# A change to a kernel

A Trainium2 kernel in raw Bass for eight cores. Each change is traced through the code before it is run; then its result is given, and at the end why.

## The inputs

From the reference program:

~~~python
D_MODEL = 1024
BATCH = 1
SEQ = 1024
DEPTH = 1
N_MEM = 256
EPS = 1e-5
Q_BLOCK = 128
NEG = -1e30
DIFF_HEADS = 8
DIFF_HD = 64
DIFF_W = DIFF_HEADS * 2 * DIFF_HD
DIL_GROUPS = ((128, 1), (512, 4), (2048, 16))
DIL_HEADS = 4
DIL_HD = 128
DIL_W = len(DIL_GROUPS) * DIL_HEADS * DIL_HD
DIL_OUT = DIL_HEADS * DIL_HD
X_HEADS = 4
X_HD = D_MODEL // X_HEADS
D_FF = 2816
CONV_W = 3
IN_SIZES = (DIFF_W, DIFF_W, DIFF_W, DIL_W, DIL_W, DIL_W, 2 * D_MODEL)
N_IN = sum(IN_SIZES)
SPLIT_POINTS = tuple(sum(IN_SIZES[:i + 1]) for i in range(len(IN_SIZES) - 1))
kernel_name = "hybrid_diff_dilated_gated_block"
_drawn_inputs = setup_inputs
def setup_inputs(seed: int = 0) -> dict:
    key = jax.random.key(seed)
    ks = jax.random.split(key, 24)
    f32 = jnp.float32
    def w(k, fan_in, fan_out):
        return jax.random.normal(k, (DEPTH, fan_in, fan_out), f32) * fan_in ** -0.5
    def gain(k, shape):
        return 1.0 + 0.02 * jax.random.normal(k, shape, f32)
    return {
        "x": jax.random.normal(ks[0], (BATCH, SEQ, D_MODEL), f32),
        "mem": jax.random.normal(ks[1], (BATCH, N_MEM, D_MODEL), f32),
        "mix_norm_g": gain(ks[2], (DEPTH, D_MODEL)),
        "w_in": w(ks[3], D_MODEL, N_IN),
        "b_gate": 0.02 * jax.random.normal(ks[4], (DEPTH, 2 * D_MODEL), f32),
        "lam_q1": 0.1 * jax.random.normal(ks[5], (DEPTH, DIFF_HD), f32),
        "lam_k1": 0.1 * jax.random.normal(ks[6], (DEPTH, DIFF_HD), f32),
        "lam_q2": 0.1 * jax.random.normal(ks[7], (DEPTH, DIFF_HD), f32),
        "lam_k2": 0.1 * jax.random.normal(ks[8], (DEPTH, DIFF_HD), f32),
        "diff_subln_g": gain(ks[9], (DEPTH, 2 * DIFF_HD)),
        "w_branch_diff": w(ks[10], DIFF_W, D_MODEL),
        "w_branch_dil": w(ks[11], DIL_OUT, D_MODEL),
        "w_out": w(ks[12], D_MODEL, D_MODEL),
        "cross_norm_g": gain(ks[13], (DEPTH, D_MODEL)),
        "mem_norm_g": gain(ks[14], (DEPTH, D_MODEL)),
        "w_cq": w(ks[15], D_MODEL, D_MODEL),
        "w_ckv": w(ks[16], D_MODEL, 2 * D_MODEL),
        "w_co": w(ks[17], D_MODEL, D_MODEL),
        "ffn_norm_g": gain(ks[18], (DEPTH, D_MODEL)),
        "w_up": w(ks[19], D_MODEL, 2 * D_FF),
        "conv_w": jax.random.normal(ks[20], (DEPTH, CONV_W, D_FF), f32) * CONV_W ** -0.5,
        "conv_b": 0.02 * jax.random.normal(ks[21], (DEPTH, D_FF), f32),
        "w_down": w(ks[22], D_FF, D_MODEL),
        "final_norm_g": gain(ks[23], (D_MODEL,)),
    }
def setup_inputs(seed=0):
    import zlib
    import numpy as np
    out = dict(_drawn_inputs(seed))
    spreads = {}
    factors = {'mix_norm_g': 3.422,
     'b_gate': 8.0,
     'lam_q1': 8.0,
     'lam_k2': 3.228,
     'diff_subln_g': 5.628,
     'cross_norm_g': 8.0,
     'mem_norm_g': 8.0,
     'ffn_norm_g': 3.913,
     'conv_b': 5.384,
     'final_norm_g': 2.907}
    for name, (base, spread) in spreads.items():
        noise = np.random.default_rng([zlib.crc32(name.encode()), seed]).standard_normal(out[name].shape)
        drawn = base * np.exp(spread * noise) if base else spread * noise
        out[name] = __import__('jax').numpy.asarray(drawn.astype(out[name].dtype))
    for name, factor in factors.items():
        out[name] = (out[name] * factor).astype(out[name].dtype)
    return out
~~~

## The kernel

This version passes the check below. Parts that the changes do not touch are left out, as marked.

~~~python
import math
from contextlib import ExitStack
import numpy as np
import concourse.bass as bass
from concourse import mybir
ALU = mybir.AluOpType
ACT = mybir.ActivationFunctionType
AX_X = mybir.AxisListType.X
F32 = mybir.dt.float32
F32R = mybir.dt.float32r
CORES = 8
P = 128
D = 1024
S = 1024
MEM = 256
EPS = 1e-5
NK = D // P
HALF = 512
OWN = S // CORES
HALO = 2
Q = HALO + OWN
POS_Q = S - Q
POS_OWN = S - OWN
NB = S // P
# ... lines 25 to 27 left out
X_H = 4
FF_T = 2816 // P
# ... lines 30 to 40 left out
KEPT_KEYS = DIL_H * DIL_KEYS_1
W_MEM = 0
W_DIL = W_MEM + 2 * NK
W_DIFF = W_DIL + 9 * DIL_H
# ... lines 45 to 47 left out
W_BR_DIFF = W_BR_DIL + NK // 2
W_OUT = W_BR_DIFF + NK
W_CQ = W_OUT + NK
# ... lines 51 to 64 stand in the diff
RAW = 5
SPLIT = 4
TAIL_RAW = 16
TAIL_FREE = (4, 5, 7, 9, 14, 15)
TAIL_SLOTS = TAIL_FREE + tuple(i for i in range(TAIL_RAW) if i not in TAIL_FREE)
DOWN_SPLIT = 4
PAIRS = 6
# ... lines 72 to 84 left out
def ring_order():
    order = [("w", n) for n in range(W_DIL)]
# ... lines 87 to 98 left out
RING = ring_order()
RING_AT = {key: i for i, key in enumerate(RING)}
C_MIX, C_CROSS, C_MEM, C_FFN = (NK * i for i in range(4))
# ... lines 102 to 113 left out
STAGED = 4
# ... lines 115 to 122 left out
def plan():
    fill, turned, done = {}, {}, {}
    def project(key, tile=None):
        fill[key] = len(fill)
        if tile is not None:
            done[tile] = len(fill)
# ... lines 129 to 152 left out
    for key in (("p1", 0), ("p1", 1), ("ph1",), ("pt", 0), ("pt", 1), ("pt", 2), ("ph", 2), ("pt", 3), ("ph", 3)):
# ... lines 154 to 177 left out
    for name, first in (("br_diff", W_BR_DIFF), ("out", W_OUT), ("cq", W_CQ), ("co", W_CO)):
        for v in range(NK // 2):
            done[first + 2 * v] = len(fill) + 1
            project((name, v), first + 2 * v + 1)
            if name == "cq" and v >= 2:
                g = v - 2
                if g:
                    cross_outputs(0)
                project(("xs", g))
# ... lines 187 to 197 stand in the diff
        turn(("o", h - 1))
    for i in range(2):
        turn(("a", h, i))
    if h % 2:
        turn(("o", h))
FILL, TURN, DONE = plan()
def turn_banks():
    bank, before, last = {}, {}, {}
    for key, i in TURN.items():
        bank[key] = 0 if key[0] == "kt" else i % 2
        before[key] = last.get(bank[key])
        last[bank[key]] = key
    return bank, before
# ... lines 211 to 218 stand in the diff
    mv_dram = nc.dram_tensor("mem_values", [P, 2 * D], F32, kind="Internal").ap()
    xt_dram = nc.dram_tensor("x_by_token", [NK, P, S], F32, kind="Internal").ap()
    with ExitStack() as ctx:
        def sb(name, shape, dt=F32, scope=ctx):
            return scope.enter_context(nc.sbuf_tensor(name, shape, dt))
        def sem(name):
            return ctx.enter_context(nc.semaphore(name))
        ps = ctx.enter_context(nc.psum_tensor("ps", [P, 8, HALF], F32))
        SC, TB, STAT = 2, 6, 7
        idn = sb("idn", [P, P])
        ones = sb("ones", [P, 2])
        neg_half = sb("neg_half", [P, 16])
        col = sb("col", [P, C_ALL])
        small = sb("small", [P, 64])
# ... lines 233 to 236 left out
        lam_dot, lam_exp = small[:, 2:4], small[:, 4:6]
# ... lines 238 to 240 left out
        own_stats = small[:, 21:23]
        neg_all, den_all, own_weight = (small[:, at:at + 1] for at in (18, 19, 20))
        sign = small[:, 25:26]
        slope = dl_small[:, 0:1]
        dl_mx, dl_m = dl_small[:, 1:11], dl_small[:, 11:16]
# ... lines 246 to 251 stand in the diff
                return [sb(p[0], p[1], p[2] if len(p) > 2 else F32, scope) for p in parts]
        ATTN = 16632
        early = (("attn", [P, ATTN]), ("raw", [P, RAW, NK, P]), ("w_hi", [P, SPLIT, NK, P], F32R),
# ... lines 255 to 277 left out
        _, qp_hi, qp_lo = phase(("gap6", [P, 10352]), ("qp_hi", [P, 2, 5, P], F32R), ("qp_lo", [P, 2, 5, P], F32R))
# ... lines 279 to 286 left out
        _, wk = phase(("gap7", [P, ATTN + RAW * D]), ("wk", [P, 2, DIL_H, NK, P]))
# ... lines 288 to 294 left out
        _, mn_f = phase(("gap0", [P, 10 * S]), ("mn_f", [P, NK, MEM]))
# ... lines 296 to 298 left out
        _, k_rows = phase(("gap3", [P, to_keys + KEPT_KEYS]), ("k_rows", [P, KEPT_KEYS]))
        _, x_more = phase(("gap2", [P, to_keys]), ("x_more", [P, 2, S]))
# ... lines 301 to 303 left out
        _, gates = phase(("gap4", [P, to_keys]), ("gates", [P, 2 * NK, Q]))
        mem_x = view(4 * S, NK * MEM).rearrange("p (k m) -> p k m", k=NK)
        mem_k = view(6 * S, NK * MEM).rearrange("p (k m) -> p k m", k=NK)
        mem_v = view(8 * S, 2 * D).rearrange("p (j e) -> p j e", j=2)
        o_flat = o_all[:, :, :].rearrange("p a b -> p (a b)")
        _, mem_sqs = phase(("gap8", [P, ATTN + RAW * D + 2 * SPLIT * D + 2 * NK * S - NK * MEM]), ("mem_sqs", [P, NK, MEM]))
        _, xt_st = phase(("gap9", [P, ATTN + RAW * D]), ("xt_st", [P, STAGED, NB, P]))
# ... lines 311 to 317 stand in the diff
                ("qpad", [P, NK, 32]), ("px", [P, X_H, MEM]), ("pxh", [P, MEM]), ("pxT", [P, 2, X_H, Q]),
# ... lines 319 to 327 stand in the diff
        w_in = [sem(f"w_in{i}") for i in range(RAW)]
        tail_in = [sem(f"tail_in{i}") for i in range(TAIL_RAW)]
        w_rounded, w_rounded_act, w_ready = (
            sem(n) for n in ("w_rounded", "w_rounded_act", "w_ready"))
        k_rounded, k_ready, q_rounded = (sem(n) for n in ("k_rounded", "k_ready", "q_rounded"))
        wk_first, wk_in = sem("wk_first"), [sem(f"wk_in{i}") for i in range(2)]
        xt_full, xt_free = sem("xt_full"), sem("xt_free")
        xt_out = [sem(f"xt_out{i}") for i in range(STAGED)]
        qp_rounded, s_done, s_taken, qpad_zero, own_row = (sem(n) for n in ("qp_rounded", "s_done", "s_taken", "qpad_zero", "own_row"))
        u_full, u_free = sem("u_full"), sem("u_free")
        pj_ready, pj_free = sem("pj_ready"), sem("pj_free")
        pair_free = sem("pair_free")
        tb_full, tb_free = sem("tb_full"), sem("tb_free")
        mem_sq, mem_sum, mem_ss, mem_stat, mem_spread = (
            sem("mem_" + n) for n in ("sq", "sum", "ss", "stat", "spread"))
        mem_in = [sem(f"mem_in{i}") for i in range(3)]
        w_first = [sem(f"w_first{i}") for i in range(HALVED)]
        mem_rows, mem_scaled = sem("mem_rows"), sem("mem_scaled")
        mem_out, mem_back = sem("mem_out"), sem("mem_back")
        x_in = [sem(f"x_in{i}") for i in range(NK)]
# ... lines 348 to 354 stand in the diff
            sem("dl_" + n) for n in ("s", "sum", "max", "neg", "exp", "rec", "prob", "zero"))
        df_s, df_max, df_hstat, df_neg, df_exp, df_rec, df_coef, df_scaled, df_comb, df_halo, df_turned = (
            sem("df_" + n) for n in ("s", "max", "hstat", "neg", "exp", "rec", "coef", "scaled", "comb", "halo", "turned"))
        gate_ok, sub_halo, sub_sq, sub_ss, sub_ms, sub_root, sub_spread, sub_ok = (
            sem(n) for n in ("gate_ok", "sub_halo", "sub_sq", "sub_ss", "sub_ms", "sub_root", "sub_spread", "sub_ok"))
# ... lines 360 to 370 stand in the diff
        block = ctx.enter_context(nc.Block())
        def bank(b, n=HALF):
            return ps[:, b, 0:n]
        def banks(b, n):
            return ps[:, b:b + -(-n // HALF), :].rearrange("p b n -> p (b n)")[:, 0:n]
        def pj_bank(key):
            return FILL[key] % MEM_BANKS if key[0] in ("mk", "mv") else (FILL[key] + 1) % 2
        def pj(key, n, rows=P):
            return ps[0:rows, pj_bank(key), 0:n]
# ... lines 380 to 388 stand in the diff
            return raw[:, RING_AT["w", n] % RAW] if n < W_TAIL else tail_raw[:, TAIL_SLOTS[(n - W_TAIL) % TAIL_RAW]]
        def down_tile(f):
            return raw_tile(FF_TILE["down", f]).rearrange("p k e -> p (k e)")
        def arrived(i):
            return w_in[i % RAW], 16 * (i // RAW + 1)
        def x_block(b):
            return raw[:, RING_AT["x", b] % RAW]
        def turned_x(k):
            return TB - 2 * (k % 2)
        def by_block(ap):
            return ap.rearrange("p (i c r) -> p r c i", c=2, r=4)
        def loaded(n):
# ... lines 401 to 406 stand in the diff
            if by_act(i):
                return w_rounded_act, i + 1
            return w_rounded, sum(not by_act(j) for j in range(i + 1))
# ... lines 410 to 415 left out
        def over(ap, n):
            return ap.unsqueeze(1).to_broadcast([P, n, ap.shape[-1]])
        @block.sync
        def _(sp):
            def fill_ring(i):
                kind, n = RING[i]
# ... lines 422 to 436 left out
                sp.dma_start(raw[:, i % RAW], source).then_inc(w_in[i % RAW], 16)
            def load(n):
                if n < W_TAIL + len(TAIL_FREE):
                    sp.wait_ge(tb_full, TURN["do", DIL_H - 1] + 1)
                    sp.wait_ge(diff_table, 2)
                elif n < W_TAIL + TAIL_RAW:
# ... lines 443 to 448 stand in the diff
                sp.dma_start(raw_tile(n), w_stream[n]).then_inc(s, 16)
            def load_keys(g):
# ... lines 451 to 513 left out
            for i in range(to_own + DIL_H - 1, len(RING)):
                fill_ring(i)
                ahead = i - RING_AT["w", W_DIFF + 12]
# ... lines 517 to 536 left out
        def _(pool):
# ... lines 538 to 549 left out
            def root(means, mean_ok, value, signal):
                pool.wait_ge(mean_ok, value)
                pool.tensor_tensor(means, means, neg_half[0:means.shape[0], 0:means.shape[-1]],
                                   ALU.pow).then_inc(signal, 1)
# ... lines 554 to 610 left out
                if i == SPLIT_NO[dil_tile("k", 0, DIL_H - 1)]:
                    clear_queries()
                    dil_tables()
# ... lines 614 to 627 stand in the diff
            def wait_bank(key):
                if key[0] in ("mk", "mv"):
                    if FILL[key] >= MEM_BANKS:
                        pe.wait_ge(pj_free, FILL[key] - MEM_BANKS + 1)
                else:
                    pe.wait_ge(pj_free, FILL[key] - 1)
            def project(key, n, hi, lo, cols, between=()):
                place = SPLIT_NO[n] % SPLIT
                out_ap = pj(key, cols.stop - cols.start)
                if key[-1] == 0:
                    pe.wait_ge(*ready(SPLIT_NO[n]))
                wait_bank(key)
                for k in range(NK):
                    pe.matmul(out_ap, w_hi[:, place, k, :], hi[:, k, cols], start=(k == 0), stop=False)
                    pe.matmul(out_ap, w_hi[:, place, k, :], lo[:, k, cols], start=False, stop=False)
                    last = pe.matmul(out_ap, w_lo[:, place, k, :], hi[:, k, cols], start=False, stop=(k == NK - 1))
                    if between and 1 <= k <= STEPS:
                        between.pop(0)()
                last.then_inc(pj_ready, 1)
# ... lines 647 to 663 left out
            def token_sums(b, squares, tiles, size):
                for c, first in enumerate(tiles):
                    for k in range(len(squares)):
                        tokens = first if isinstance(first, slice) else slice(first, first + size)
                        last = pe.matmul(ps[0:size, b, c:c + 1], squares[k][:, tokens], ones[:, 0:1],
                                         start=(k == 0), stop=(k == len(squares) - 1))
                return last
# ... lines 671 to 750 left out
            def project_window(key, n):
# ... lines 752 to 754 left out
                for k in range(NK):
                    out_ap = pj(key, DIL_KEYS_1)
# ... lines 757 to 783 left out
            def scores(n):
# ... lines 785 to 787 left out
                for r in range(4):
                    out_ap = ps[:, SC + 2 * g + r // 2, r % 2 * 256:(r % 2 + 1) * 256]
# ... lines 790 to 840 left out
            def dil_out(h):
# ... lines 842 to 844 left out
                out_ap = bank(tb(key), Q)
# ... lines 846 to 962 left out
            for j in range(2 * NK):
# ... lines 964 to 978 left out
                if j == GATES_EARLY + 6:
                    pe.wait_ge(sub_root, 1)
                    for h in range(DIFF_H):
                        for t, first in enumerate(Q_TILES):
                            last = spread(SC + h // 3, sub_rt[:, 2 * h + t:2 * h + t + 1], (h % 3) * Q + first, Q_TILE)
# ... lines 984 to 995 stand in the diff
                    pe.wait_ge(*loaded(n))
                    for k in range(NK):
                        if gated is not None and j == 0:
                            gated(k)
                        last = pe.matmul(ps[:, pair_bank(key), j * Q:(j + 1) * Q], raw_tile(n)[:, k, :], source[:, k, :],
                                         start=(k == 0), stop=(k == NK - 1))
# ... lines 1002 to 1008 stand in the diff
                    last = spread(TB, st_rt[i][:, t:t + 1], first, Q_TILE)
                last.then_inc(st_spread, 1)
            for v in range(NK // 2):
                key = ("br_dil", v)
                wait_pair(key)
                pe.wait_ge(*loaded(W_BR_DIL + v))
# ... lines 1015 to 1043 left out
            def cross_turns(g):
                heads = (2 * g, 2 * g + 1)
# ... lines 1046 to 1079 left out
            for v in range(NK // 2):
                project_pair(("cq", v), (W_CQ + 2 * v, W_CQ + 2 * v + 1), xg,
                             None if v else lambda k: pe.wait_ge(xg_ok, k + 1))
# ... lines 1083 to 1094 left out
                if v == NK // 2 - 1:
                    cross_turns(1)
                cross_out(v, 0)
# ... lines 1098 to 1107 stand in the diff
                        own_spread(1)
                if kind == "down":
                    if f == 0:
                        for k in range(NK):
                            pe.matmul(ps[:, 4 + k // 4, (k % 4) * P:(k % 4 + 1) * P], x_own[:, k, HALO:Q], idn[:, :],
                                      start=(k % 4 == 0), stop=False, skip_group_check=True)
                    pe.wait_ge(d_ready, f + 1)
                    pe.wait_ge(m_ready, f + 1)
# ... lines 1116 to 1127 left out
        def _(dve):
# ... lines 1129 to 1168 left out
            for n in range(2 * NK):
                if n <= NK // 2:
                    dve.wait_ge(pj_ready, FILL["mk", n] + 1)
                    dve.tensor_copy(mem_k[:, n, :], pj(("mk", n), MEM)).then_inc(pj_free, 1)
# ... lines 1173 to 1191 left out
                if n == NK:
                    first = mem_k[:, 0:NK // 2 + 1, :]
# ... lines 1194 to 1206 left out
            for h, (key, at) in enumerate(K_ROWS):
                dve.wait_ge(pj_ready, FILL[key] + 1)
                dve.tensor_tensor(k_rows[:, at].rearrange("p (b i) -> p b i", b=NB), pj(key, DIL_KEYS_1).rearrange("p (b i) -> p b i", b=NB),
                                  rstd_window[:, :, 94:], ALU.mult).then_inc(pj_free, 1)
            def take_query(g, h):
                key, queries = ("dq", g, h), dl_q[:, g - 1, h, :]
                dve.wait_ge(pj_ready, FILL[key] + 1)
# ... lines 1214 to 1217 left out
                take_query(1, h)
            take_query(2, 0)
            dve.wait_ge(lam_in, 16)
# ... lines 1221 to 1239 stand in the diff
                for half in range(2):
                    if half and between is not None:
                        between()
                    key = ("qp", n, half)
                    heads = slice(64 * half, 64 * half + 64)
# ... lines 1245 to 1250 left out
                    dve.tensor_tensor(lo[:, 4].rearrange("p (h i) -> p h i", h=2)[:, :, 0:HALO], rows[:, :, 0:HALO],
                                      hi[:, 4].rearrange("p (h i) -> p h i", h=2)[:, :, 0:HALO], ALU.subtract).then_inc(pj_free, 1)
# ... lines 1253 to 1335 left out
            def take_weighed(r):
                halo = 8 if r >= 2 else 0
                for q in range(4):
# ... lines 1339 to 1343 left out
                    for c in range(2):
                        for j in range(2):
                            at = c * (192 + halo) + 32 * j
                            out_ap = dl_u[1][:, k, :, HALO:Q].rearrange("p k h (i s r) -> p r s k h i", s=4, r=4)[:, r, c + 2 * j]
# ... lines 1348 to 1353 left out
                    out_ap = dl_u[0][:, k, :, HALO:Q].rearrange("p k h (i r) -> p r k h i", r=4)[:, r]
# ... lines 1355 to 1452 left out
            def take_two(key, out_ap, other, op):
                dve.wait_ge(pj_ready, FILL[key] + 1)
                dve.tensor_tensor(out_ap, two(key), other, op).then_inc(pair_free, 1)
# ... lines 1456 to 1475 left out
            dve.tensor_scalar(rstd[:, 0, :], bank(TB, Q), X_SCALE, None, ALU.mult).then_inc(st_scaled, 1)
            dve.wait_ge(st_scaled, 1)
            def query(v):
                key = ("cq", v)
                take_two(key, qx[:, 2 * v:2 * v + 2, :], over(rstd[:, 0, :], 2), ALU.mult)
                dve.wait_ge(pair_free, pair_no(key) + 1)
                dve.wait_ge(const_ok, 4 + DIL_H)
                dve.tensor_copy(qpad[:, 2 * v:2 * v + 2, 0:HALO], qx[:, 2 * v:2 * v + 2, 0:HALO]).then_inc(qpad_ok, 1)
            def cross_max(g):
                key = ("xs", g)
                scores = ps[:, pair_bank(key), 0:2 * MEM].rearrange("p (h m) -> p h m", h=2)
# ... lines 1487 to 1494 stand in the diff
                dve.reciprocal(x_rd[:, heads], x_den[:, heads]).then_inc(pair_free, 1)
                dve.wait_ge(pair_free, pair_no(("xs", g)) + 1)
                dve.tensor_tensor(px[:, heads, :], px[:, heads, :], x_rd[:, heads].unsqueeze(2).to_broadcast([P, 2, MEM]),
                                  ALU.mult).then_inc(xs_prob, 1)
            def take_values_of(h):
                dve.wait_ge(pj_ready, FILL["xo", h] + 1)
                dve.tensor_copy(co[:, 2 * h:2 * h + 2, :], two(("xo", h))).then_inc(pair_free, 1)
            def halo_max(g):
                key, rows = ("xh", g), slice(64 * g, 64 * g + 64)
                dve.wait_ge(pj_ready, FILL[key] + 1)
                dve.tensor_reduce(xh_mx[rows], ps[rows, pair_bank(key), 0:MEM], AX_X, ALU.max).then_inc(xh_max, 1)
# ... lines 1506 to 1526 left out
            for v in range(NK // 2):
                k = slice(2 * v, 2 * v + 2)
# ... lines 1529 to 1559 stand in the diff
            dve.tensor_scalar(fin_rt, fin_sum[:, 0:1], fin_sum[:, 1:2], EPS, ALU.add, ALU.add).then_inc(fin_stat, 1)
            dve.wait_ge(gain_in, 16)
            dve.wait_ge(fin_stat, 2)
            for i in range(2):
                cols = slice(i * HALF, (i + 1) * HALF)
# ... lines 1565 to 1567 left out
        def _(act):
            def turn_out(key, out_ap, source):
                act.wait_ge(tb_full, TURN[key] + 1)
                act.activation(out_ap, source, ACT.Copy).then_inc(tb_free, 1)
# ... lines 1572 to 1587 left out
            def split_x(k):
                gain = col[:, C_MIX + k:C_MIX + k + 1]
                act.activation(h_hi[:, k, :].rearrange("p (r c i) -> p r c i", r=4, c=2), by_block(x_slot[k % len(x_slot)]), ACT.Copy,
                               scale=gain).then_inc(x_hi, 1)
# ... lines 1592 to 1607 left out
            for k in range(NK):
                act.wait_ge(mem_in[min(k // 2, 2)], 16)
                act.activation(mn_f[:, k, :], mem_x[:, k, :], ACT.Copy,
                               scale=col[:, C_MEM + k:C_MEM + k + 1]).then_inc(mem_scaled, 1)
# ... lines 1612 to 1669 left out
            def take_far(r):
# ... lines 1671 to 1676 left out
                for c in range(2):
                    scale = x_rt[:, 2 * r + c:2 * r + c + 1]
# ... lines 1679 to 1681 left out
                    last = act.activation(dl_pT[r % 2][:, c, at:at + 64].rearrange("p (s h i) -> p s h i", s=2, h=DIL_H), far, ACT.Copy,
                                          scale=scale)
                last.then_inc(tb_free, 1)
            def take_far_halo(r):
# ... lines 1686 to 1688 left out
                for b, (c, at) in enumerate(((0, 192), (1, 192), (1, 196))):
                    last = act.activation(dl_pT[r % 2][:, c, at:at + DIL_H], blocks[:, b, :, r - 2], ACT.Copy,
                                          scale=x_rt[:, 2 * r + c:2 * r + c + 1])
                last.then_inc(tb_free, 1)
            def dil_out(h):
                key = ("do", h)
                act.wait_ge(tb_full, TURN[key] + 1)
                act.activation(o_all[:, DIFF_H + h, :], bank(tb(key), Q), ACT.Copy).then_inc(tb_free, 1)
            def diff_out(h):
# ... lines 1698 to 1700 left out
                act.activation(o_all[:, h, HALO:Q], bank(tb(key), OWN), ACT.Copy).then_inc(tb_free, 1)
            def diff_copies(h):
                copies = []
                for i in range(2):
                    copies.append(lambda key=("a", h, i), i=i:
                                  turn_out(key, df_aT[:, 4 * i:4 * i + 4, 0:OWN], blocks_of(key, 4)))
                return copies
            def keys_over(copies, keys):
                for key, at in keys:
                    for copy in copies[:STEPS]:
# ... lines 1711 to 1719 stand in the diff
            round_absorbed(0)
            take_turned_keys(2)
            round_absorbed(1)
# ... lines 1723 to 1728 left out
            for r in range(4):
                row = dl_p[:, r].rearrange("p g n -> p (g n)")
                act.activation(row, row, ACT.Exp, bias=dl_m[:, r:r + 1], accum_out=dl_den[:, r:r + 1]).then_inc(dl_exp, 1)
            act.activation(dl_ph, dl_ph, ACT.Exp, bias=dl_m[:, 4:5], accum_out=dl_den[:, 4:5]).then_inc(dl_exp, 1)
# ... lines 1733 to 1783 left out
            act.activation(sq[:, :, :], o_all[:, 0:DIFF_H, :], ACT.Square).then_inc(sub_sq, 1)
            act.wait_ge(pj_free, FILL["gate", 2 * NK - 1] + 1)
            for at in (NK, 0):
                act.activation(gates[:, at:at + NK, :], gates[:, at:at + NK, :], ACT.Sigmoid).then_inc(gate_ok, 1)
            def feed(name, v, c_gain):
                act.wait_ge(pair_free, pair_no((name, v)) + 1)
                for k in (2 * v, 2 * v + 1):
                    act.activation(xg[:, k, :], x_own[:, k, :], ACT.Copy,
                                   scale=col[:, c_gain + k:c_gain + k + 1]).then_inc(xg_ok, 1)
                act.activation(sq[:, 2 * v:2 * v + 2, :], x_own[:, 2 * v:2 * v + 2, :], ACT.Square).then_inc(sq_ok, 1)
# ... lines 1794 to 1800 stand in the diff
                                   accum_out=x_den[:, h:h + 1]).then_inc(xs_exp, 1)
            def cross_turned(g):
                key = ("xp", g)
                act.wait_ge(tb_full, TURN[key] + 1)
                act.activation(pxT[:, :, 2 * g:2 * g + 2, HALO:Q],
                               bank(tb(key)).rearrange("p (j h q) -> p j h q", j=2, h=2), ACT.Copy).then_inc(tb_free, 1)
# ... lines 1807 to 1811 left out
            def halo_turned(g):
                key = ("xph", g)
                act.wait_ge(tb_full, TURN[key] + 1)
                act.activation(pxT[:, :, 2 * g:2 * g + 2, 0:HALO],
                               ps[:, tb(key), 0:P].rearrange("p (j h q) -> p j h q", j=2, h=2)[:, :, :, 0:HALO], ACT.Copy).then_inc(tb_free, 1)
            for g in range(2):
                cross_exp(g)
# ... lines 1819 to 1828 stand in the diff
                if f >= DOWN_SPLIT:
                    act.wait_ge(pj_ready, DONE[FF_TILE["down", f - DOWN_SPLIT]])
                act.activation(d_hi[:, f % DOWN_SPLIT, :], down_tile(f), ACT.Copy).then_inc(d_rounded, 1)
            def round_gated(f):
                act.wait_ge(m_ok, f + 1)
# ... lines 1834 to 1845 stand in the diff
                               scale=col[:, C_CONVW + f:C_CONVW + f + 1],
                               bias=col[:, C_CONVB + f:C_CONVB + f + 1]).then_inc(conv0, 1)
                if f:
# ... lines 1849 to 1854 stand in the diff
                act.wait_ge(down_done, i + 1)
                act.activation(result_rows[:, i * HALF:(i + 1) * HALF], bank(4 + i), ACT.Square, scale=D ** -0.5,
                               accum_out=fin_sum[:, i:i + 1]).then_inc(fin_sq, 1)
def tiles_of(w, cols=slice(None)):
    return w.reshape(w.shape[0] // P, P, -1, P).transpose(2, 1, 0, 3)[cols]
def weight_stream(a):
    w_in, w_up, w_down, w_ckv = (a[n][0] for n in ("w_in", "w_up", "w_down", "w_ckv"))
    dil0, gate0 = 3 * DIFF_H, 3 * DIFF_H + 9 * DIL_H
    order = []
    for s in range(DIL_H):
        for kind in (1, 0, 2):
# ... lines 1866 to 1873 left out
    up, down = tiles_of(w_up), w_down.reshape(FF_T, P, NK, P)
    ff = {"a": lambda f: up[f], "b": lambda f: up[FF_T + f], "down": lambda f: down[f]}
    parts.append(np.stack([ff[kind](f) for kind, f in ff_order()]))
# ... lines 1877 to 1906 left out
def kernel(**inputs):
# ... lines 1908 to 1926 left out
    args = [nc.dram_tensor(n, v.shape, mybir.dt.from_np(v.dtype), kind="ExternalInput").ap()
            for n, v in in_maps[0].items()]
    args.append(nc.dram_tensor("result", (OWN, D), F32, kind="ExternalOutput").ap())
# ... lines 1930 to 1932 left out
~~~

## The check

Each version is built for the chip and then run in the instruction-level simulator with its race detector on. The run must end, and the outputs must be finite and agree with the reference within bounds. A version can fail by a data race, a semaphore race, a deadlock, NaN or inf, wrong values, a read of memory that it has not written, or a refusal by the build. The simulator fills memory that was never written with NaN and refuses most reads of bytes that still belong to an earlier tile.

## Change 1, to the kernel above

~~~diff
--- before.py
+++ after.py
@@ -51,14 +51,32 @@
 W_CO = W_CQ + NK
 W_FF = W_CO + NK
 FF_LAG = 3
+FF_GROUP = 4
+FF_GROUPS = -(-FF_T // FF_GROUP)
 def ff_order():
     order = []
     for f in range(FF_T + FF_LAG):
         if f < FF_T:
-            order += [("a", f), ("b", f)]
+            order.append(("a", f))
+        if f == 0:
+            order += [("b", i) for i in range(FF_GROUP)]
+        if f % FF_GROUP < 2:
+            first = FF_GROUP * (f // FF_GROUP + 1) + 2 * (f % FF_GROUP)
+            order += [("b", i) for i in range(first, min(first + 2, FF_T))]
         if f >= FF_LAG:
             order.append(("down", f - FF_LAG))
     return order
+def ff_steps():
+    for f in range(FF_T + FF_LAG):
+        if f < FF_T:
+            yield "a", f
+        late = 1 if f < FF_GROUP else 0
+        if f < FF_T and f % FF_GROUP == late:
+            yield "bt", f // FF_GROUP
+        if f < FF_T and f % FF_GROUP == late + 1:
+            yield "bT", f // FF_GROUP
+        if f >= FF_LAG:
+            yield "down", f - FF_LAG
 FF_TILE = {key: W_FF + i for i, key in enumerate(ff_order())}
 W_TOTAL = W_FF + len(FF_TILE)
 DOWN_NO = {FF_TILE["down", f]: f for f in range(FF_T)}
@@ -187,11 +205,9 @@
                 project(("xh", g))
                 if g:
                     cross_outputs(1)
-    for kind, f in ff_order():
-        if kind == "a":
-            done[FF_TILE[kind, f]] = len(fill) + 1
-        else:
-            project((kind, f), FF_TILE[kind, f])
+    for kind, f in ff_steps():
+        if kind != "bT":
+            project((kind, f), FF_TILE.get((kind, f)))
     return fill, turned, done
 def diff_turns(turn, h):
     if h % 2:
@@ -211,8 +227,9 @@
 TURN_BANK, TURN_BEFORE = turn_banks()
 FIRST_PAIR = FILL["br_dil", 0]
 KEYS_NO = {key: i for i, key in enumerate(key for key in FILL if key[0] == "k")}
-N_PAIRS = FILL["b", 0] - FIRST_PAIR
-UP_RING = 4
+N_PAIRS = FILL["a", 0] - FIRST_PAIR
+UP_RING = 3
+GATE_NO = {FF_TILE["b", f]: f for f in range(FF_T)}
 Q_TILES, Q_TILE = (0, Q - 66), 66
 def trunk_layer(nc, x, mem, w_stream, columns, ident, lambdas, final_gain, bias_diff, bias_diff_halo, bias_dil, bias_dil_halo, out):
     mk_dram = nc.dram_tensor("mem_keys", [P, NK * MEM], F32, kind="Internal").ap()
@@ -246,6 +263,7 @@
         dl_den, dl_rd = dl_small[:, 16:21], dl_small[:, 21:26]
         mem_rt, x_rt, sub_rt = small[:, 34:36], small[:, 36:44], small[0:Q_TILE, 44:60]
         st_rt = [small[0:Q_TILE, 60:62], small[0:Q_TILE, 62:64]]
+        tok_rt = small[:, 28:29]
         fin_sum, fin_rt = small[:, 26:28], small[:, 6:7]
         def phase(*parts):
             with ExitStack() as scope:
@@ -311,7 +329,7 @@
         lam_rows = o_flat[:, 2 * MEM:2 * MEM + 4 * 64].rearrange("p (i e) -> p i e", i=4)
         lam_tmp = o_flat[:, 3 * MEM:3 * MEM + 2 * 64].rearrange("p (i e) -> p i e", i=2)
         mem_rstd, sq_mem = o_flat[:, 0:MEM], o_flat[:, MEM:2 * MEM]
-        tail = (("tail_raw", [P, TAIL_RAW, NK, P]), ("gap1", [P, ATTN - TAIL_RAW * D + (RAW - 1) * D]),
+        tail = (("tail_raw", [P, TAIL_RAW, NK, P]), ("b_hi", [P, FF_GROUP, NK, P], F32R), ("gap1", [P, ATTN - TAIL_RAW * D + (RAW - 1) * D - FF_GROUP * D]),
                 ("result_rows", [P, D]),
                 ("y_dil", [P, NK, Q]), ("y", [P, NK, Q]), ("x_own", [P, NK, Q]), ("xg", [P, NK, Q]), ("sq", [P, NK, Q]),
                 ("rstd", [P, 4, Q]), ("sq_sum", [P, Q]), ("mk", [P, NK, MEM]), ("mv", [P, 2, D]), ("qx", [P, NK, Q]),
@@ -319,9 +337,16 @@
                 ("co", [P, NK, Q]), ("x_st", [P, 24]), ("ab", [P, 3, 2, Q]), ("cv", [P, 3, OWN]), ("mm", [P, 3, OWN]),
                 ("m_hi", [P, 3, OWN], F32R), ("m_lo", [P, 3, OWN], F32R), ("d_hi", [P, DOWN_SPLIT, D], F32R),
                 ("d_lo", [P, DOWN_SPLIT, D], F32R), ("gain_row", [P, D]))
-        (tail_raw, _, result_rows, y_dil, y, x_own, xg, sq, rstd, sq_sum, mk, mv, qx, qpad, px, pxh, pxT, co, x_st, ab, cv, mm,
+        (tail_raw, b_hi, _, result_rows, y_dil, y, x_own, xg, sq, rstd, sq_sum, mk, mv, qx, qpad, px, pxh, pxT, co, x_st, ab, cv, mm,
          m_hi, m_lo, d_hi, d_lo, gain_row) = phase(*tail)
         assert sum(math.prod(p[1][1:]) for p in tail) <= to_keys
+        def over_tail(name, first, shape, dt):
+            names = [p[0] for p in tail]
+            at = sum(math.prod(p[1][1:]) for p in tail[:names.index(first)])
+            return phase(("under_" + name, [P, at]), (name, shape, dt))[1]
+        b_lo = over_tail("b_lo", "mk", [P, FF_GROUP, NK, P], F32R)
+        b_rows = over_tail("b_rows", "y_dil", [P, 2, HALF], F32)
+        xg_hi, xg_lo = over_tail("xg_hi", "qx", [P, NK, OWN], F32R), over_tail("xg_lo", "px", [P, NK, OWN], F32R)
         x_mx, x_den, x_rd, x_nm = x_st[:, 0:4], x_st[:, 4:8], x_st[:, 8:12], x_st[:, 16:20]
         xh_mx, xh_nm, xh_den, xh_rd = (x_st[:, at:at + 1] for at in (12, 13, 14, 15))
         const_in, cols_in, idn_in, const_ok, warm = sem("const_in"), sem("cols_in"), sem("idn_in"), sem("const_ok"), sem("warm")
@@ -348,7 +373,7 @@
         x_sq, x_acc, x_ss, x_ms, x_root, x_spread, x_rstd = (
             sem("x_" + n) for n in ("sq", "acc", "ss", "ms", "root", "spread", "rstd"))
         x_hi, x_lo, own_joined, own_normed = sem("x_hi"), sem("x_lo"), sem("own_joined"), sem("own_normed")
-        lam_in, lam_dots, lam_exps, lam_ok = sem("lam_in"), sem("lam_dots"), sem("lam_exps"), sem("lam_ok")
+        lam_in, lam_ok = sem("lam_in"), sem("lam_ok")
         dil_table_in, diff_table_in = sem("dil_table_in"), sem("diff_table_in")
         dil_table, diff_table = sem("dil_table"), sem("diff_table")
         dl_s, dl_sum, dl_max, dl_neg, dl_exp, dl_rec, dl_prob, dl_zero = (
@@ -360,11 +385,13 @@
         y_ok, own_in = sem("y_ok"), sem("own_in")
         xg_ok, sq_ok, sq_added, st_ss, st_ms, st_root, st_spread, st_scaled = (
             sem(n) for n in ("xg_ok", "sq_ok", "sq_added", "st_ss", "st_ms", "st_root", "st_spread", "st_scaled"))
-        qpad_ok, xs_max, xs_neg, xs_exp, xs_prob = (sem(n) for n in ("qpad_ok", "xs_max", "xs_neg", "xs_exp", "xs_prob"))
+        qpad_ok, xs_max, xs_exp, xs_prob = (sem(n) for n in ("qpad_ok", "xs_max", "xs_exp", "xs_prob"))
         xh_max, xh_exp, xh_prob = (sem(n) for n in ("xh_max", "xh_exp", "xh_prob"))
-        conv0, conv1, conv2, gelu_ok, m_ok, m_rounded, m_ready = (
-            sem(n) for n in ("conv0", "conv1", "conv2", "gelu_ok", "m_ok", "m_rounded", "m_ready"))
+        conv0, conv_ok, gelu_ok, m_ok, m_rounded, m_ready = (
+            sem(n) for n in ("conv0", "conv_ok", "gelu_ok", "m_ok", "m_rounded", "m_ready"))
         d_rounded, d_ready, down_done = sem("d_rounded"), sem("d_ready"), sem("down_done")
+        b_rounded, b_ready, b_ready_dve, xg_split, b_rows_ok = (
+            sem(n) for n in ("b_rounded", "b_ready", "b_ready_dve", "xg_split", "b_rows_ok"))
         gain_in, fin_sq, fin_stat, fin_done, fin_out = (
             sem(n) for n in ("gain_in", "fin_sq", "fin_stat", "fin_done", "fin_out"))
         TABLES = 2 + 4 + 2 + 5
@@ -380,9 +407,9 @@
         def tb(key):
             return TB + TURN_BANK[key]
         def pair_no(key):
-            return N_PAIRS + key[1] if key[0] == "b" else FILL[key] - FIRST_PAIR
+            return N_PAIRS + key[1] if key[0] == "a" else FILL[key] - FIRST_PAIR
         def pair_bank(key):
-            return key[1] % UP_RING if key[0] == "b" else (pair_no(key) + SC) % PAIRS
+            return key[1] % UP_RING if key[0] == "a" else (pair_no(key) + SC) % PAIRS
         def two(key):
             return ps[:, pair_bank(key), 0:2 * Q].rearrange("p (j q) -> p j q", j=2)
         def raw_tile(n):
@@ -401,6 +428,16 @@
             if n < W_TAIL:
                 return arrived(RING_AT["w", n])
             return tail_in[(n - W_TAIL) % TAIL_RAW], 16 * ((n - W_TAIL) // TAIL_RAW + 1)
+        def by_pool(f):
+            return f < FF_GROUP or f % 2 == 1
+        def low_ready(f):
+            if by_pool(f):
+                return b_ready, sum(by_pool(i) for i in range(f + 1))
+            return b_ready_dve, sum(not by_pool(i) for i in range(f + 1))
+        def group(g):
+            return range(FF_GROUP * g, min(FF_GROUP * (g + 1), FF_T))
+        def turned_gate(f):
+            return ps[:, TB + (f // FF_GROUP + 1) % 2, f % FF_GROUP * P:(f % FF_GROUP + 1) * P]
         def by_act(i):
             return i < BY_ACT
         def rounded(i):
@@ -443,6 +480,8 @@
                     sp.wait_ge(tb_full, TURN["o", DIFF_H - 1] + 1)
                 elif n - TAIL_RAW in DOWN_NO:
                     sp.wait_ge(d_ready, DOWN_NO[n - TAIL_RAW] + 1)
+                elif n - TAIL_RAW in GATE_NO:
+                    sp.wait_ge(*low_ready(GATE_NO[n - TAIL_RAW]))
                 else:
                     sp.wait_ge(pj_ready, DONE[n - TAIL_RAW])
                 s, _ = loaded(n)
@@ -614,14 +653,19 @@
             pool.wait_ge(pj_ready, FILL["v", DIFF_H - 1, 1] + 1)
             pool.memset(qpad[:, :, :], 0.0).then_inc(const_ok, 1)
             root(sub_rt, sub_ms, 1, sub_root)
-            for i in range(2):
-                root(st_rt[i], st_ms, i + 1, st_root)
-            for f in range(FF_T):
-                n = FF_TILE["down", f]
-                pool.wait_ge(*loaded(n))
-                pool.wait_ge(d_rounded, f + 1)
-                pool.tensor_tensor(d_lo[:, f % DOWN_SPLIT, :], down_tile(f), d_hi[:, f % DOWN_SPLIT, :].bitcast(F32),
-                                   ALU.subtract).then_inc(d_ready, 1)
+            root(st_rt[0], st_ms, 1, st_root)
+            def low_gate(f):
+                pool.wait_ge(b_rounded, f + 1)
+                pool.tensor_tensor(b_lo[:, f % FF_GROUP], raw_tile(FF_TILE["b", f]), b_hi[:, f % FF_GROUP].bitcast(F32),
+                                   ALU.subtract).then_inc(b_ready, 1)
+            pool.wait_ge(pj_ready, FILL["xo", X_H - 1] + 1)
+            for f in group(0):
+                low_gate(f)
+            root(st_rt[1], st_ms, 2, st_root)
+            root(tok_rt, st_ms, 3, st_root)
+            for f in range(FF_GROUP, FF_T):
+                if by_pool(f):
+                    low_gate(f)
             root(fin_rt, fin_stat, 1, fin_stat)
         @block.tensor
         def _(pe):
@@ -984,12 +1028,12 @@
                     last.then_inc(sub_spread, 1)
             pe.wait_ge(sub_ok, 3)
             def wait_pair(key):
-                if key[0] == "b" and key[1] < UP_RING:
+                if key[0] == "a" and key[1] < UP_RING:
                     pe.wait_ge(pair_free, max(i for i in range(N_PAIRS) if (i + SC) % PAIRS == key[1]) + 1)
                 elif pair_no(key) < PAIRS and pair_bank(key) < SC:
                     pe.wait_ge(pj_free, FIRST_PAIR)
                 elif pair_no(key) >= PAIRS:
-                    pe.wait_ge(pair_free, pair_no(key) - (UP_RING if key[0] == "b" else PAIRS) + 1)
+                    pe.wait_ge(pair_free, pair_no(key) - (UP_RING if key[0] == "a" else PAIRS) + 1)
             def project_pair(key, tiles, source, gated=None):
                 wait_pair(key)
                 for j, n in enumerate(tiles):
@@ -1002,7 +1046,10 @@
                 last.then_inc(pj_ready, 1)
             def own_sums(i):
                 pe.wait_ge(sq_added, i + 1)
-                token_sums(STAT, [sq_sum[:, :]], Q_TILES, Q_TILE).then_inc(st_ss, 1)
+                last = token_sums(STAT, [sq_sum[:, :]], Q_TILES, Q_TILE)
+                if i:
+                    last = pe.matmul(ps[:, STAT, 2:3], sq_sum[:, HALO:Q], ones[:, 0:1], start=True, stop=True)
+                last.then_inc(st_ss, 1)
             def own_spread(i):
                 pe.wait_ge(st_root, i + 1)
                 for t, first in enumerate(Q_TILES):
@@ -1098,10 +1145,43 @@
             cross_values(1)
             for v in range(NK // 2):
                 cross_out(v, 1)
-            for kind, f in ff_order():
-                if kind == "b":
-                    project_pair(("b", f), (FF_TILE["a", f], FF_TILE["b", f]), xg,
-                                 None if f else lambda k: pe.wait_ge(xg_ok, NK + k + 1))
+            def gate_rows(g):
+                key, n = ("bt", g), len(group(g))
+                if g:
+                    pe.wait_ge(b_rows_ok, 2 * g - 1)
+                else:
+                    pe.wait_ge(pair_free, max(i for i in range(N_PAIRS) if (i + SC) % PAIRS == UP_RING) + 1)
+                    pe.wait_ge(xg_split, 2)
+                for f in group(g):
+                    pe.wait_ge(*low_ready(f))
+                out_ap = ps[:, UP_RING, 0:n * P]
+                for k in range(NK):
+                    pe.matmul(out_ap, xg_hi[:, k, :], b_hi[:, 0:n, k, :], start=(k == 0), stop=False)
+                    pe.matmul(out_ap, xg_hi[:, k, :], b_lo[:, 0:n, k, :], start=False, stop=False)
+                    last = pe.matmul(out_ap, xg_lo[:, k, :], b_hi[:, 0:n, k, :], start=False, stop=(k == NK - 1))
+                last.then_inc(pj_ready, 1)
+            def turn_gates(g):
+                pe.wait_ge(b_rows_ok, 2 * g + 1)
+                if g >= 2:
+                    pe.wait_ge(m_ok, FF_GROUP * (g - 1))
+                for i in range(len(group(g))):
+                    last = pe.transpose(turned_gate(FF_GROUP * g + i), b_rows[:, g % 2, i * P:(i + 1) * P], idn[:, :])
+                last.then_inc(b_rows_ok, 1)
+            for kind, f in ff_steps():
+                if kind == "bt":
+                    gate_rows(f)
+                if kind == "bT":
+                    turn_gates(f)
+                if kind == "a":
+                    key = ("a", f)
+                    wait_pair(key)
+                    pe.wait_ge(*loaded(FF_TILE[key]))
+                    for k in range(NK):
+                        if f == 0:
+                            pe.wait_ge(xg_ok, NK + k + 1)
+                        last = pe.matmul(ps[:, pair_bank(key), 0:Q], raw_tile(FF_TILE[key])[:, k, :], xg[:, k, :],
+                                         start=(k == 0), stop=(k == NK - 1))
+                    last.then_inc(pj_ready, 1)
                     if f == 0:
                         own_sums(1)
                     if f == 1:
@@ -1221,19 +1301,19 @@
             dve.wait_ge(cols_in, 16)
             for i in range(2):
                 dve.tensor_tensor_reduce(lam_tmp[:, i, :], lam_rows[:, 2 * i, :], lam_rows[:, 2 * i + 1, :], 1.0, 0.0, ALU.mult, ALU.add,
-                                         lam_dot[:, i:i + 1]).then_inc(lam_dots, 1)
+                                         lam_dot[:, i:i + 1]).then_inc(lam_ok, 1)
             dve.tensor_scalar(sub_gain, col[:, C_SUB:C_SUB + 1], 1.0 - LAM_INIT, None, ALU.mult).then_inc(lam_ok, 1)
-            dve.wait_ge(lam_exps, 1)
+            dve.wait_ge(lam_ok, 4)
             dve.scalar_tensor_tensor(neglam, lam_exp[:, 1:2], -LAM_INIT, lam_exp[:, 0:1], ALU.add,
                                      ALU.subtract).then_inc(lam_ok, 1)
-            dve.wait_ge(lam_ok, 2)
+            dve.wait_ge(lam_ok, 5)
             dve.scalar_tensor_tensor(sign, col[:, C_COMB + 1:C_COMB + 2], neglam, col[:, C_COMB:C_COMB + 1],
                                      ALU.mult, ALU.add).then_inc(lam_ok, 1)
             dve.wait_ge(idn_in, 16)
             by_row = idn[:, :].rearrange("p (j i) -> p j i", j=PARTS)
             dve.tensor_reduce(part_mask, by_row, AX_X, ALU.add).then_inc(lam_ok, 1)
             dve.tensor_reduce(sel[:, 0:TURN_BLOCK], idn[:, :].rearrange("p (j i) -> p i j", j=PARTS), AX_X, ALU.add).then_inc(lam_ok, 1)
-            dve.wait_ge(lam_ok, 5)
+            dve.wait_ge(lam_ok, 8)
             dve.tensor_scalar(sign_mask, part_mask, sign, None, ALU.mult)
             dve.tensor_copy(sel[:, TURN_BLOCK:].rearrange("p (j i) -> p j i", i=TURN_BLOCK), over(sel[:, 0:TURN_BLOCK], PARTS - 1))
             def low_absorbed(n, between=None):
@@ -1487,8 +1567,8 @@
                 heads = slice(2 * g, 2 * g + 2)
                 dve.wait_ge(pj_ready, FILL[key] + 1)
                 dve.tensor_reduce(x_mx[:, heads], scores, AX_X, ALU.max).then_inc(xs_max, 1)
-                dve.wait_ge(xs_max, g + 1)
-                dve.tensor_scalar(x_nm[:, heads], x_mx[:, heads], -1.0, None, ALU.mult).then_inc(xs_neg, 1)
+                dve.wait_ge(xs_max, 2 * g + 1)
+                dve.tensor_scalar(x_nm[:, heads], x_mx[:, heads], -1.0, None, ALU.mult).then_inc(xs_max, 1)
             def cross_norm(g):
                 heads = slice(2 * g, 2 * g + 2)
                 dve.wait_ge(xs_exp, 2 * g + 2)
@@ -1529,31 +1609,48 @@
                 take_two(("co", v), x_own[:, k, :], x_own[:, k, :], ALU.add)
             add_squares(1)
             own_mean(1)
+            dve.tensor_scalar(tok_rt, ps[:, STAT, 2:3], 1.0 / D, EPS, ALU.mult, ALU.add).then_inc(st_ms, 1)
+            dve.wait_ge(xg_split, 1)
+            dve.tensor_tensor(xg_lo[:, :, :], xg[:, :, HALO:Q], xg_hi[:, :, :].bitcast(F32), ALU.subtract).then_inc(xg_split, 1)
             dve.wait_ge(st_spread, 2)
             dve.tensor_tensor(rstd[:, 1, :], bank(TB, Q), col[:, C_MASK:C_MASK + Q], ALU.mult).then_inc(st_scaled, 1)
             dve.wait_ge(st_scaled, 2)
+            def low_down(f):
+                dve.wait_ge(d_rounded, f + 1)
+                dve.tensor_tensor(d_lo[:, f % DOWN_SPLIT, :], down_tile(f), d_hi[:, f % DOWN_SPLIT, :].bitcast(F32),
+                                  ALU.subtract).then_inc(d_ready, 1)
+            def low_gate(f):
+                dve.wait_ge(b_rounded, f + 1)
+                dve.tensor_tensor(b_lo[:, f % FF_GROUP], raw_tile(FF_TILE["b", f]), b_hi[:, f % FF_GROUP].bitcast(F32),
+                                  ALU.subtract).then_inc(b_ready_dve, 1)
             def gated(f):
                 dve.wait_ge(gelu_ok, f + 1)
                 if f >= 3:
                     dve.wait_ge(m_ready, f - 2)
-                dve.tensor_tensor(mm[:, f % 3, :], cv[:, f % 3, :], ab[:, f % 3, 1, HALO:Q], ALU.mult).then_inc(m_ok, 1)
+                dve.wait_ge(b_rows_ok, 2 * (f // FF_GROUP) + 2)
+                dve.tensor_tensor(mm[:, f % 3, :], cv[:, f % 3, :], turned_gate(f), ALU.mult).then_inc(m_ok, 1)
             def split_gated(f):
                 dve.wait_ge(m_rounded, f + 1)
                 dve.tensor_tensor(m_lo[:, f % 3, :], mm[:, f % 3, :], m_hi[:, f % 3, :].bitcast(F32),
                                   ALU.subtract).then_inc(m_ready, 1)
             for f in range(FF_T):
-                take_two(("b", f), ab[:, f % 3], over(rstd[:, 1, :], 2), ALU.mult)
+                dve.wait_ge(pj_ready, FILL["a", f] + 1)
+                dve.tensor_tensor(ab[:, f % 3, 0, :], ps[:, pair_bank(("a", f)), 0:Q], rstd[:, 1, :], ALU.mult).then_inc(pair_free, 1)
                 if f:
                     gated(f - 1)
                 dve.wait_ge(conv0, f + 1)
-                for tap, done in ((1, conv1), (2, conv2)):
+                for tap in (1, 2):
                     w_tap = col[:, C_CONVW + tap * FF_T + f:C_CONVW + tap * FF_T + f + 1]
                     dve.scalar_tensor_tensor(cv[:, f % 3, :], ab[:, f % 3, 0, tap:tap + OWN], w_tap, cv[:, f % 3, :],
-                                             ALU.mult, ALU.add).then_inc(done, 1)
+                                             ALU.mult, ALU.add).then_inc(conv_ok, 1)
                     if tap == 1:
-                        dve.wait_ge(conv1, f + 1)
+                        dve.wait_ge(conv_ok, 2 * f + 1)
                 if f:
                     split_gated(f - 1)
+                low_down(f)
+                ahead = FF_GROUP * (f // FF_GROUP + 1) + f % FF_GROUP
+                if ahead < FF_T and not by_pool(ahead):
+                    low_gate(ahead)
             gated(FF_T - 1)
             split_gated(FF_T - 1)
             dve.wait_ge(fin_sq, 2)
@@ -1711,9 +1808,9 @@
                         copy()
                     del copies[:STEPS]
                     round_keys(key, at)
-            act.wait_ge(lam_dots, 2)
+            act.wait_ge(lam_ok, 3)
             act.wait_ge(cols_in, 16)
-            act.activation(lam_exp, lam_dot, ACT.Exp).then_inc(lam_exps, 1)
+            act.activation(lam_exp, lam_dot, ACT.Exp).then_inc(lam_ok, 1)
             act.wait_ge(qpad_zero, 2)
             take_turned_keys(0)
             take_turned_keys(1)
@@ -1794,7 +1891,7 @@
             for v in range(NK // 2):
                 feed("out", v, C_CROSS)
             def cross_exp(g):
-                act.wait_ge(xs_neg, g + 1)
+                act.wait_ge(xs_max, 2 * g + 2)
                 for j in range(2):
                     h = 2 * g + j
                     act.activation(px[:, h, :], ps[:, pair_bank(("xs", g)), j * MEM:(j + 1) * MEM], ACT.Exp, bias=x_nm[:, h:h + 1],
@@ -1819,10 +1916,23 @@
                 halo_exp(g)
                 cross_turned(g)
                 halo_turned(g)
+            def round_gate(f):
+                act.wait_ge(*loaded(FF_TILE["b", f]))
+                if f >= FF_GROUP:
+                    act.wait_ge(pj_ready, FILL["bt", f // FF_GROUP - 1] + 1)
+                act.activation(b_hi[:, f % FF_GROUP], raw_tile(FF_TILE["b", f]), ACT.Copy).then_inc(b_rounded, 1)
+            def take_gates(g):
+                n = len(group(g)) * P
+                act.wait_ge(pj_ready, FILL["bt", g] + 1)
+                act.wait_ge(st_root, 3)
+                if g >= 2:
+                    act.wait_ge(b_rows_ok, 2 * (g - 1))
+                act.activation(b_rows[:, g % 2, 0:n], ps[:, UP_RING, 0:n], ACT.Copy, scale=tok_rt).then_inc(b_rows_ok, 1)
             for v in range(NK // 2):
                 feed("co", v, C_FFN)
+                round_gate(v)
             def gelu(f):
-                act.wait_ge(conv2, f + 1)
+                act.wait_ge(conv_ok, 2 * f + 2)
                 act.activation(cv[:, f % 3, :], cv[:, f % 3, :], ACT.Gelu).then_inc(gelu_ok, 1)
             def round_down(f):
                 act.wait_ge(*loaded(FF_TILE["down", f]))
@@ -1834,12 +1944,16 @@
                 if f >= 3:
                     act.wait_ge(pj_ready, DONE[FF_TILE["down", f - 3]])
                 act.activation(m_hi[:, f % 3, :], mm[:, f % 3, :], ACT.Copy).then_inc(m_rounded, 1)
+            act.wait_ge(xg_ok, 2 * NK)
+            act.activation(xg_hi[:, :, :], xg[:, :, HALO:Q], ACT.Copy).then_inc(xg_split, 1)
+            GATES_AT = {FF_GROUP * g - FF_GROUP + 1 + i: [f for f in (FF_GROUP * g + 2 * i, FF_GROUP * g + 2 * i + 1) if f < FF_T]
+                        for g in range(1, FF_GROUPS) for i in range(2)}
             for f in range(2):
                 round_down(f)
             for f in range(FF_T):
                 if f:
                     gelu(f - 1)
-                act.wait_ge(pair_free, pair_no(("b", f)) + 1)
+                act.wait_ge(pair_free, pair_no(("a", f)) + 1)
                 if f >= 3:
                     act.wait_ge(m_ok, f - 2)
                 act.activation(cv[:, f % 3, :], ab[:, f % 3, 0, 0:OWN], ACT.Identity,
@@ -1849,6 +1963,10 @@
                     round_gated(f - 1)
                 if f + 2 < FF_T:
                     round_down(f + 2)
+                if f % FF_GROUP == (1 if f < FF_GROUP else 0):
+                    take_gates(f // FF_GROUP)
+                for i in GATES_AT.get(f, ()):
+                    round_gate(i)
             gelu(FF_T - 1)
             round_gated(FF_T - 1)
             for i in range(2):
~~~

### Trace

1. Hunks in order.
 - `ff_order` changes the stream: b tiles come in groups of four, ahead of use. `ff_steps` gives the PE order a, bt, bT, down.
 - `plan` drops b fills and adds bt fills.
 - `UP_RING` becomes 3, `N_PAIRS` counts to a 0, and `GATE_NO` is new.
 - `tok_rt` is `small[:, 28:29]`.
 - `tail` gains `b_hi`. `b_lo`, `b_rows`, `xg_hi` and `xg_lo` lie over mk/mv, y_dil, qx and px.
 - Semaphores: `lam_dots`/`lam_exps` merge into `lam_ok`, `xs_neg` into `xs_max`, and conv1/conv2 into `conv_ok`. `b_rounded`, `b_ready`, `b_ready_dve`, `xg_split` and `b_rows_ok` are new.
 - SP slot release for b tiles uses `low_ready`.
 - Pool does low gates for 0..3 and odd f; the down low parts move to DVE.
 - PE gains `gate_rows` (bank 3) and `turn_gates` (banks 6, 7), and a third column sum in STAT.
 - DVE: `tok_rt`, `xg_lo`, `low_down`, `low_gate`; `gated` reads PSUM.
 - ACT: `round_gate`, `take_gates`, `xg_hi`.

2. Stream order by hand.
 - f=0: a0, b0..b3, b4, b5 (first = 4). f=1: a1, b6, b7. f=2: a2. f=3: a3, down0. f=4: a4, b8, b9, down1.
 - At f=16, b20 and b21 enter. At f=17, first is 22 and the range is empty; at f=20, range(24, 22) is empty.
 - Each b 0..21 appears once, and `FF_TILE.get(("bt", g))` gives None, which `project` accepts.

3. Do fills agree with PE increments? Both walk `ff_steps`. a and bt each add one to `pj_ready`, while bT adds none and is excluded from `project`. Printed a and bt increments match; the down increment is in lines left out.

4. Merged `lam_ok`. DVE adds two dots and `sub_gain` (3), ACT waits 3 and makes 4, and DVE waits 4. Then neglam 5, wait 5, sign 6, part_mask 7, sel 8, wait 8. The printed counts hold; any other waiter on it is in lines left out.

5. `xs_max`: max makes 2g+1, the wait is 2g+1, the negation makes 2g+2, and ACT waits 2g+2. `conv_ok`: tap 1 makes 2f+1 and tap 2 makes 2f+2, which `gelu` awaits. DVE alone increments both.

6. `b_rows_ok` has two incrementers. ACT g=0 makes 1, PE turn 0 makes 2, ACT g=1 makes 3, PE turn 1 makes 4. Could ACT's g=1 precede PE's turn 0? ACT waits `FILL["bt", 1] + 1`, and gate_rows(1) follows turn_gates(0) on PE. The Trainium skill's TensorE page says matmuls complete in program order, so the order holds.

7. Space. `gap1` is 16632 - 16384 + 4096 - 4096 = 248 elements, positive, and the total is unchanged. `b_lo` needs 4096, and mk plus mv are 2048 + 2048. `b_rows` needs 1024 of y_dil's 1040; `xg_hi` 1024 of qx's 1040; `xg_lo` 1024 of px's 4·256 = 1024. All fit.

8. Does Pool overwrite mk/mv early? It waits `FILL["xo", X_H - 1] + 1`, the last cross values on PE, so the key and value readers in the printed order are done.

9. PSUM banks. a uses 0..2, bt uses 3, down uses 4 and 5, turned gates use bank 7 for even g and 6 for odd g.
 - Bank 7 also holds the sums. turn_gates(0) waits `b_rows_ok` 1, behind ACT's `st_root` 3, behind `st_ms` 3 from DVE's read of `ps[:, STAT, 2:3]`. Ordered.
 - Bank 6: turn_gates(1) waits `b_rows_ok` 3, which ACT gives at f=4 after DVE's a4 take, later than the `rstd[:, 1, :]` read.

10. Now the first trips across DVE and ACT. DVE f=0 runs in order: wait for a0, write `ab`, increment `pair_free` to N_PAIRS+1; wait `conv0` 1; two taps (`conv_ok` 2); `low_down(0)`; then
 `ahead = FF_GROUP * (f // FF_GROUP + 1) + f % FF_GROUP`
 which is 4·1 + 0 = 4. `by_pool(4)` is `4 < 4 or 4 % 2 == 1`, false. So `low_gate(4)` runs in DVE trip 0 and waits `b_rounded` >= 5.

11. Does `low_down(0)` pass? ACT does `round_down(0)` and `round_down(1)` before its loop. down0 is stream index 12 of the FF part, whose slot holds a co tile 16 earlier, released by the co fill. It passes.

12. Who makes `b_rounded` 5? Only `round_gate` increments it. The feed loop gives v = 0..3, so 4. The fifth comes through `GATES_AT`: for g=1, i=0 the key is 4 - 4 + 1 + 0 = 1, with tiles [4, 5]; for i=1 the key is 2, with [6, 7]. Key 0 does not exist, so `round_gate(4)` sits at the end of ACT trip f=1.

13. Can ACT reach the end of trip 1 while DVE stands in trip 0? ACT trip 0 needs `pair_free` N_PAIRS+1 (given), adds `conv0`, and does `round_down(2)`; down2 is FF index 20, and its slot's previous tile is index 4, b3, released by Pool's `low_gate(3)`. Trip 1 opens with `gelu(0)`, satisfied by `conv_ok` 2, and then
 `act.wait_ge(pair_free, pair_no(("a", f)) + 1)`
 with f=1, that is N_PAIRS+2. That increment is DVE's take of a1, at the head of DVE trip 1, behind the blocked `low_gate(4)` on the same in-order queue.

14. Could something else raise `pair_free` to N_PAIRS+2? Its numbering is one increment per pair: `take_two`, the reciprocals for xs and xh, `take_values_of`, each matched by waits of `pair_no(key) + 1`. After a0 the count is N_PAIRS+1, and a1 alone supplies the next. Could `b_rounded` get a fifth count elsewhere? No other line increments it. The cycle is closed: DVE trip 0 waits on ACT trip 1's tail, and ACT trip 1's head waits on DVE trip 1.

15. Other engines. PE issues a0, a1, bt0, a2 and then stops at turn_gates(0), because `take_gates(0)` also sits late in ACT trip 1. Pool's odd-gate work waits `b_rounded` 6. SP stalls on b4's `low_ready`. None of them supplies either missing count.

16. Operands: `xg_lo` on DVE reads two SBUF inputs over all partitions, and `gated` has one PSUM input beside SBUF. Legal as the PSUM page states. `pool` reads only SBUF for `tok_rt` and b tiles. Matmul width n·128 is at most 512, one bank.

17. Weighing. The bank reuse, overlays and merged counts close on the printed lines. The cycle in steps 10 to 14 is certain on every schedule, because both waits are on in-order queues and each missing increment stands behind the other. The forecast is a hang in the first feed-forward trip, with DVE held on `b_rounded` 5 and ACT on `pair_free`.

Verdict before the run: it deadlocks (chance of passing: 3 in 100).

### Result

The version deadlocked.

~~~text
DeadlockException: Deadlock detected!
simulate(): machine quiescent with 28 timeline(s) still parked — deadlock:
  core 0 I-442: parked on SemWait { wait: SyncWait { sync_type: semaphore, id: 248, ant_name: Some("b_ready_dve"), wait_mode: sem_ge_imm, wait_value: Some(1), wait_reg: None }, receive_overhead_ns: 0 }
  core 0 I-4553: parked on SemWait { wait: SyncWait { sync_type: semaphore, id: 250, ant_name: Some("b_rows_ok"), wait_mode: sem_ge_imm, wait_value: Some(1), wait_reg: None }, receive_overhead_ns: 29 }
  core 0 I-6119: parked on SemWait { wait: SyncWait { sync_type: semaphore, id: 246, ant_name: Some("b_rounded"), wait_mode: sem_ge_imm, wait_value: Some(5), wait_reg: None }, receive_overhead_ns: 7 }
  core 0 I-7033: parked on SemWait { wait: SyncWait { sync_type: semaphore, id: 150, ant_name: Some("pair_free"), wait_mode: sem_ge_imm, wait_value: Some(30), wait_reg: None }, receive_overhead_ns: 8 }
[cut]
~~~

## Trying a fix

Steps 10 to 14 found it: I-6119 (`b_rounded` 5) is DVE's `low_gate(4)`, and `pair_free` 30 is ACT's wait in trip 1. `GATES_AT` rounds one trip late, again at f=4; moving its keys a trip earlier supplies `b_rounded` before DVE needs it.

~~~diff
--- before.py
+++ after.py
@@ -1649,6 +1649,6 @@
                     split_gated(f - 1)
                 low_down(f)
-                ahead = FF_GROUP * (f // FF_GROUP + 1) + f % FF_GROUP
-                if ahead < FF_T and not by_pool(ahead):
+                ahead = FF_GROUP * (f // FF_GROUP + 1) + 2 * (f % FF_GROUP)
+                if f % FF_GROUP < 2 and ahead < FF_T:
                     low_gate(ahead)
             gated(FF_T - 1)
@@ -1947,5 +1947,5 @@
             act.wait_ge(xg_ok, 2 * NK)
             act.activation(xg_hi[:, :, :], xg[:, :, HALO:Q], ACT.Copy).then_inc(xg_split, 1)
-            GATES_AT = {FF_GROUP * g - FF_GROUP + 1 + i: [f for f in (FF_GROUP * g + 2 * i, FF_GROUP * g + 2 * i + 1) if f < FF_T]
+            GATES_AT = {FF_GROUP * g - FF_GROUP + i: [f for f in (FF_GROUP * g + 2 * i, FF_GROUP * g + 2 * i + 1) if f < FF_T]
                         for g in range(1, FF_GROUPS) for i in range(2)}
             for f in range(2):
@@ -1960,12 +1960,12 @@
                                scale=col[:, C_CONVW + f:C_CONVW + f + 1],
                                bias=col[:, C_CONVB + f:C_CONVB + f + 1]).then_inc(conv0, 1)
+                if f % FF_GROUP == (1 if f < FF_GROUP else 0):
+                    take_gates(f // FF_GROUP)
+                for i in GATES_AT.get(f, ()):
+                    round_gate(i)
                 if f:
                     round_gated(f - 1)
                 if f + 2 < FF_T:
                     round_down(f + 2)
-                if f % FF_GROUP == (1 if f < FF_GROUP else 0):
-                    take_gates(f // FF_GROUP)
-                for i in GATES_AT.get(f, ()):
-                    round_gate(i)
             gelu(FF_T - 1)
             round_gated(FF_T - 1)
~~~

Two hidden cycles are closed as well. `take_gates(0)` now precedes `round_gated(0)`, whose `m_ok` needs `b_rows_ok` 2. Down 6 and 7 need the slots of b8 and b10, so gates round before `round_down`, and `low_gate(10)` moves to DVE trip 5. Each b tile is still rounded and split once, in order, with the space total unchanged. The left-out uses of `small` and `lam_ok` remain a risk, as do races that the hang hid. Chance of passing: 71 in 100.

The patched version passed the check.

The pass confirms that the three hunks together close the hang, and that `small` and `lam_ok` raise no report; the patched version was not run on a chip, and no hunk was tested alone. The patch cures the cycle and keeps the change. By the printed waits, gate rounding need only precede `round_down`; placing it ahead of `round_gated` as well is more order than these cycles need. "Down 6 and 7 need the slots of b8 and b10" is false for down6: its slot held down1, but b14, loaded earlier, reuses b8's.

## Why change 1 failed

An increment queued behind its own dependent never comes: that follows from the code and from the Trainium skill's statement that the ScalarE and VectorE queues are strict FIFO. The load queue adds an edge, as SP loads nothing past a tile whose slot is unreleased. Before the change no b tile was rounded; `pj_ready` released its slot, and `gated` read its product from `ab`. A chip would hang too (not run).

The trace in hindsight. Steps 10 to 14 decided it. Step 15's SP stall on b4 matches `b_ready_dve` 1, and its PE stop matches `b_rows_ok` 1. Step 14's one-increment-per-pair count rested partly on left-out lines, as did the down increment in step 3; that the wait for 30 is still parked supports the former. The trace did not look past the first cycle. It missed `round_down(3)` ahead of `round_gate(4)`: down3 is entry 22 of the feed-forward stream and reuses the slot of b5, entry 6, which must first be rounded. Step 15 noted that `take_gates(0)` sits late but did not follow it back to `m_ok`. The patched version keeps the overlays and merged semaphores of steps 4 to 9, so the check accepts them.

To carry over. When work is moved ahead between two in-order engines, write each engine's instructions in order, from trip 0 until the pattern of trips repeats, and place every new wait's increment against them. Here trips 0 and 1 are not enough: the slot of b10 matters only at ACT trip 5. Then repeat this for the slot release that the shared load queue needs.
